# A change to a kernel

A Trainium2 kernel in raw Bass. Each change is traced through the code before it is run; then its result is given, and at the end why.

## The inputs

From the reference program:

~~~python
D_MODEL = 1024
BATCH = 1
SEQ = 512
DEPTH = 1
HEAD_DIM = 64
SB_HEADS = 8
DIL_GROUPS = ((128, 1), (512, 4), (2048, 16))
DIL_KV_HEADS = 4
DIL_Q_HEADS = DIL_KV_HEADS * len(DIL_GROUPS)
D_FF = 2816
ROPE_THETA = 10000.0
RMS_EPS = 1e-6
Q_BLOCK = 128
SB_W = SB_HEADS * HEAD_DIM
DQ_W = DIL_Q_HEADS * HEAD_DIM
DKV_W = DIL_KV_HEADS * HEAD_DIM
IN_SIZES = (SB_W, SB_W, SB_W, DQ_W, DKV_W, DKV_W, 2 * D_MODEL)
IN_WIDTH = SB_W * 3 + DQ_W + 2 * DKV_W + 2 * D_MODEL
kernel_name = "hybrid_stickbreak_dilated_macaron"
_drawn_inputs = setup_inputs
def setup_inputs(seed: int = 0) -> dict:
    key = jax.random.key(seed)
    ks = jax.random.split(key, 20)
    def w(k, shape, fan_in):
        return jax.random.normal(k, shape, jnp.float32) * fan_in ** -0.5
    def gain(k, shape):
        return 1.0 + 0.05 * jax.random.normal(k, shape, jnp.float32)
    L = DEPTH
    return {
        "x": jax.random.normal(ks[0], (BATCH, SEQ, D_MODEL), jnp.float32),
        "g_ffn1": gain(ks[1], (L, D_MODEL)),
        "w1_a": w(ks[2], (L, D_MODEL, D_FF), D_MODEL),
        "w3_a": w(ks[3], (L, D_MODEL, D_FF), D_MODEL),
        "w2_a": w(ks[4], (L, D_FF, D_MODEL), D_FF),
        "g_mix": gain(ks[5], (L, D_MODEL)),
        "w_in": w(ks[6], (L, D_MODEL, IN_WIDTH), D_MODEL),
        "b_gate": 0.01 * jax.random.normal(ks[7], (L, 2 * D_MODEL), jnp.float32),
        "w_sb_out": w(ks[8], (L, SB_W, D_MODEL), SB_W),
        "w_dil_out": w(ks[9], (L, DKV_W, D_MODEL), DKV_W),
        "w_o": w(ks[10], (L, D_MODEL, D_MODEL), D_MODEL),
        "g_ffn2": gain(ks[11], (L, D_MODEL)),
        "w1_b": w(ks[12], (L, D_MODEL, D_FF), D_MODEL),
        "w3_b": w(ks[13], (L, D_MODEL, D_FF), D_MODEL),
        "w2_b": w(ks[14], (L, D_FF, D_MODEL), D_FF),
        "g_final": gain(ks[15], (D_MODEL,)),
    }
def setup_inputs(seed=0):
    import zlib
    import numpy as np
    out = dict(_drawn_inputs(seed))
    spreads = {}
    factors = {'b_gate': 31.981, 'g_ffn2': 3.006}
    for name, (base, spread) in spreads.items():
        noise = np.random.default_rng([zlib.crc32(name.encode()), seed]).standard_normal(out[name].shape)
        drawn = base * np.exp(spread * noise) if base else spread * noise
        out[name] = __import__('jax').numpy.asarray(drawn.astype(out[name].dtype))
    for name, factor in factors.items():
        out[name] = (out[name] * factor).astype(out[name].dtype)
    return out
~~~

## The kernel

This version passes the check below. Parts that the changes do not touch are left out, as marked.

~~~python
from contextlib import ExitStack
import numpy as np
import concourse.bass as bass
from concourse import mybir
P = 128
SEQ = 512
D = 1024
KD = D // P
FF = 2816
NF = FF // P
CHUNKS = ((0, 8), (8, 8), (16, 6))
HD = 64
SB_PAIRS = 4
DL_PAIRS = 2
NG = 3
DIL = 4
BLK = SEQ // P
EPS = 1e-6
NEG = -1e30
RING = 4
FFN_UNITS = 3 * NF + 2
FFN_A = 0
MIX = 2 * NF + len(CHUNKS) * KD
MIX_UNITS = 3 * SB_PAIRS + (NG + 2) * DL_PAIRS
GATE = MIX + MIX_UNITS
END = GATE + KD
# ... lines 27 to 32 stand in the diff
SB_AT = (0, 512, 768)
def chunk_base(base, c):
    return base + sum(2 * n + KD for _, n in CHUNKS[:c])
def unit_width(u):
    for base in (FFN_A, FFN_B):
        for c, (_, n) in enumerate(CHUNKS):
            at = chunk_base(base, c) + 2 * n
            if at <= u < at + KD:
                return n * P
    if END <= u < WO:
        return END_COLS[(u - END) % 3][1]
    return KD * P
def sb_block(i):
    for b, parts in enumerate(SB_BANKS):
        for blk, col in parts:
# ... lines 48 to 91 stand in the diff
FINS = [w for kind, w in MIX_STEPS if kind == "fin"]
def mix_kind(u):
    n = u - MIX
    if n < 3 * SB_PAIRS:
        return ("q", "k", "v")[n % 3], n // 3, 0
    n -= 3 * SB_PAIRS
    g = n % (NG + 2)
    return ("rq" if g < NG else ("rk", "rv")[g - NG]), n // (NG + 2), min(g, NG - 1)
ROPES = [u for u in FINS if mix_kind(u)[0] in ("rq", "rk")]
TURNED = [u for u in FINS if mix_kind(u)[0] not in ("q", "k")]
def build(nc, A, out):
# ... lines 103 to 105 left out
    with ctx:
        def sb(name, shape, dt=F32, where=ctx):
            return where.enter_context(nc.sbuf_tensor(name, shape, dt))
        def sem(name):
            return ctx.enter_context(nc.semaphore(name))
# ... lines 111 to 118 left out
        bias = sb("bias", [P, 2, KD])
# ... lines 120 to 124 left out
        identf = sb("identf", [P, P])
        tri = sb("tri", [P, P], F32R)
        negones = sb("negones", [P, P], F32R)
        identb = sb("identb", [P, P], BF16)
        mask_sb = sb("mask_sb", [P, P], BF16)
        mask_g0 = sb("mask_g0", [P, DIL, SEQ], BF16)
        mask_g12 = sb("mask_g12", [P, 2 * P], BF16)
# ... lines 132 to 139 stand in the diff
            hid_hi = sb("hid_hi", [P, 8, SEQ], F32R, ffn)
            hid_lo = sb("hid_lo", [P, 8, SEQ], F32R, ffn)
            gate = sb("gate", [P, 2, SEQ], F32, ffn)
            act_gate = sb("act_gate", [P, 2, SEQ], F32, ffn)
            up = sb("up", [P, 2, SEQ], F32, ffn)
            prod = sb("prod", [P, 2, SEQ], F32, ffn)
            trif = prod[:, 1, 0:P]
        with ExitStack() as mix:
            ys_hi = sb("ys_hi", [P, SB_PAIRS, SEQ], F32R, mix)
            ys_lo = sb("ys_lo", [P, SB_PAIRS, SEQ], F32R, mix)
            yd_hi = sb("yd_hi", [P, DL_PAIRS, SEQ], F32R, mix)
            yd_lo = sb("yd_lo", [P, DL_PAIRS, SEQ], F32R, mix)
            with ExitStack() as att:
                raw = sb("raw", [P, 2, SEQ], F32, att)
                with ExitStack() as s:
# ... lines 155 to 157 left out
                    sv_lo = sb("sv_lo", [P, 2, BLK, P], F32R, s)
                pT_hi = sb("pT_hi", [P, DIL, SEQ], F32R, att)
                pT_lo = sb("pT_lo", [P, DIL, SEQ], F32R, att)
                prob = sb("prob", [P, 1, 6 * P], F32, att)
                dq_hi = [None, None]
                dq_lo, dk_hi, dk_lo, dv_hi, dv_lo = ([None, None] for _ in range(5))
                def dl_buffers(jp, where):
                    dq_hi[jp] = sb(f"dq_hi{jp}", [P, NG, SEQ], F32R, where)
# ... lines 166 to 173 stand in the diff
                    sk_hi = sb("sk_hi", [P, 2, SEQ], F32R, s)
                    sk_lo = sb("sk_lo", [P, 2, SEQ], F32R, s)
                    sv_hi = sb("sv_hi", [P, 2, BLK, P], F32R, s)
                dl_buffers(1, att)
                with ExitStack() as s:
                    dl_buffers(0, s)
                gsb = sb("gsb", [P, KD, SEQ], F32, att)
# ... lines 181 to 185 left out
        acc = [ctx.enter_context(nc.psum_tensor(f"acc{i}", [P, SEQ], F32)) for i in range(RING)]
        bank = [ctx.enter_context(nc.psum_tensor(f"bank{i}", [P, SEQ], F32)) for i in range(4)]
# ... lines 188 to 192 left out
        unit_done = sem("unit_done")
# ... lines 194 to 209 left out
        raw_done = sem("raw_done")
        turned = sem("turned")
        rope_step = sem("rope_step")
        op_hi_done = sem("op_hi_done")
        op_lo_done = sem("op_lo_done")
# ... lines 215 to 219 left out
        a_done = sem("a_done")
        a_hi_done = sem("a_hi_done")
        a_split = sem("a_split")
        pv_done = sem("pv_done")
        ys_hi_done = sem("ys_hi_done")
        ys_done = sem("ys_done")
# ... lines 226 to 238 stand in the diff
        merge_step = sem("merge_step")
        mg_hi_done = sem("mg_hi_done")
        mg_lo_done = sem("mg_lo_done")
        y_ready = sem("y_ready")
        out_stored = sem("out_stored")
        N_CONST = 10
        def reads(u0, i):
            n = len([u for u in range(u0 % RING, u0, RING) if not MIX <= u < GATE])
            return n + i
        block = ctx.enter_context(nc.Block())
        @block.sync
        def _(sp):
            def load(u0, i, src):
# ... lines 252 to 254 left out
                sp.dma_start(w_raw[:, s, 0:src.shape[-1]], src).then_inc(w_loaded[s], 16)
            def ffn(base, w13, w2, first):
                for c, (f0, n) in enumerate(CHUNKS):
# ... lines 258 to 274 left out
            for t, name in ((bias, "bias"), (cos, "cos"), (sin, "sin"), (rot, "rot"), (identf, "identf"),
                            (trif, "trif"), (identb, "identb"), (mask_sb, "mask_sb"), (mask_g0, "mask_g0"),
                            (mask_g12, "mask_g12")):
                dst = t if name == "trif" else t[:]
                if name[0:4] == "mask" or name == "identb":
                    dst = dst.bitcast(mybir.dt.uint16)
                sp.dma_start(dst, A[name]).then_inc(const_loaded, 16)
            ffn(FFN_A, A["w13a"], A["w2a"], True)
            with sp.Fori(0, (MIX_UNITS - 2) // 4) as i:
                for j in range(4):
                    load(MIX + j, i, A["wmix"][4 * i + j])
            for u in range(GATE - 2, GATE):
                load(u, 0, A["wmix"][u - MIX])
            with sp.Fori(0, KD // 4) as i:
                for j in range(4):
                    load(GATE + j, i, A["wgate"][4 * i + j])
            with sp.Fori(0, KD // 4) as i:
                for j in range(12):
                    c, n = END_COLS[j % 3]
                    load(END + j, 3 * i, A["wend"][4 * i + j // 3, :, c:c + n])
# ... lines 295 to 302 left out
        @block.scalar
        def _(act):
            def split_hi(u0, i, width):
# ... lines 306 to 309 left out
                act.activation(w_hi[:, s, 0:width], w_raw[:, s, 0:width], ACT.Copy).then_inc(whi_done, 1)
            def square(m, n):
                if m >= 3:
                    act.wait_ge(sum_done, (KD - 1) * n + m - 2)
                dst = sq[:, m % 2, :] if m else ssum[:]
                act.activation(dst, x[:, m, :], ACT.Square).then_inc(sq_done, 1)
            def rms(n):
                act.wait_ge(mean_done, n + 1)
                act.activation(mean[:], mean[:], ACT.Sqrt).then_inc(rms_done, 1)
            def up_pair(base, fbase, c, i, tail, n_norm=None):
                for j in (0, 1):
# ... lines 321 to 326 left out
                    act.activation(act_gate[:, j, :], gate[:, j, :], ACT.Silu).then_inc(silu_done, 1)
                    act.wait_ge(prod_done, 2 * i + (fbase + j + 1))
                    act.activation(hid_hi[:, 2 * i + (j + c), :], prod[:, j, :], ACT.Copy).then_inc(hid_hi_done, 1)
            def ffn(base, fb, n_norm, n_next):
                for c, (f0, n) in enumerate(CHUNKS):
# ... lines 332 to 353 left out
                    split_hi(1, 0, KD * P)
            act.preload_act_table_set("silu_and_others")
            ffn(FFN_A, 0, 0, 1)
            for kind, w in MIX_STEPS:
                if kind == "Ua":
                    split_hi(w + 2, 0, unit_width(w + 2))
# ... lines 360 to 366 stand in the diff
                                   bias=hbias[:, 0, w - GATE:w - GATE + 1]).then_inc(gate_done, 1)
                elif kind == "fin":
                    what, pair, g = mix_kind(w)
                    n = w - MIX
                    if what in "qk":
                        act.wait_ge(raw_done, n + 1)
                        dst = (sq_hi if what == "q" else sk_hi)[:, pair % 2, :]
                        src = raw[:, w % 2, :]
                    elif what in ("rq", "rk"):
                        act.wait_ge(rope_step, 3 * (ROPES.index(w) + 1))
                        dst = dq_hi[pair][:, g, :] if what == "rq" else dk_hi[pair][:]
                        src = roped[:]
                    else:
                        act.wait_ge(turned, TURNED.index(w) + 1)
                        if what == "v":
# ... lines 382 to 389 stand in the diff
                    if what == "v" and pair >= 2:
                        act.wait_ge(pv_done, 2 * pair - 2)
                    if what == "rq" and g == 0 and pair == 1:
                        act.wait_ge(pv_done, 2 * SB_PAIRS)
                    act.activation(dst, src, ACT.Copy).then_inc(op_hi_done, 1)
                elif kind == "scores":
                    for b in range(3):
# ... lines 397 to 401 left out
                        act.activation(e, bank[b][:, 0:SB_WIDTH[b]], ACT.Abs).then_inc(soft_step, 1)
                        act.wait_ge(soft_step, 3 * t + 1)
                        act.activation(e, e, ACT.Exp, scale=-1.0).then_inc(soft_step, 1)
                        act.wait_ge(soft_step, 3 * t + 2)
                        act.activation(e, e, ACT.Ln, bias=1.0).then_inc(soft_step, 1)
                elif kind == "suffix":
                    for b in range(3):
                        act.wait_ge(suffix_done, 3 * w + b + 1)
                        act.activation(ebuf[:, SB_AT[b]:SB_AT[b] + SB_WIDTH[b]], bank[b][:, 0:SB_WIDTH[b]],
                                       ACT.Exp).then_inc(a_done, 1)
                elif kind == "y":
                    rows = slice(HD * (w % 2), HD * (w % 2) + HD)
                    act.wait_ge(pv_done, w + 1)
                    act.activation(ys_hi[rows, w // 2, :], bank[3][rows, :], ACT.Copy).then_inc(ys_hi_done, 1)
                elif kind == "dscores":
                    n = DIL * w[0] + w[1]
# ... lines 418 to 426 stand in the diff
                    act.wait_ge(pt_turned, n + 1)
                    if r == 0 and j:
                        act.wait_ge(dpv_done, j)
                    act.activation(pT_hi[:, :, r * P:(r + 1) * P], bank[2][:].rearrange("p (b c) -> p b c", b=DIL),
# ... lines 431 to 438 stand in the diff
                    split_hi(v, 0, unit_width(v))
                    m = 4 * i + j // 3
                    if j % 3 == 0:
                        act.wait_ge(acc_read[(END + j) % RING], reads(END + j, 3 * i) + 1)
                        act.activation(gdl[:, j // 3 % 2, :], gdl[:, j // 3 % 2, :], ACT.Tanh, scale=0.5,
                                       bias=hbias[:, 1, m:m + 1]).then_inc(gate_done, 1)
                    if j % 3 == 2:
                        act.wait_ge(merge_step, m + 1)
                        act.activation(mg_hi[:, m, :], part[:, 0, :], ACT.Copy, scale=0.5).then_inc(mg_hi_done, 1)
# ... lines 448 to 454 left out
        @block.vector
        def _(dve):
            def split_lo(u0, i, width):
# ... lines 458 to 461 left out
                dve.tensor_tensor(w_lo[:, s, 0:width], w_raw[:, s, 0:width], w_hi[:, s, 0:width].bitcast(F32),
                                  ALU.subtract).then_inc(wlo_done, 1)
            def prep(m, n):
                g = gains[:, n, m:m + 1]
                dve.tensor_scalar(xg_hi[:, m, :], x[:, m, :], g, None, ALU.mult).then_inc(xg_hi_done, 1)
                dve.wait_ge(xg_hi_done, KD * n + m + 1)
                dve.scalar_tensor_tensor(xg_lo[:, m, :], x[:, m, :], g, xg_hi[:, m, :].bitcast(F32),
                                         ALU.mult, ALU.subtract).then_inc(xg_lo_done, 1)
            def add_square(m, n):
                if m:
# ... lines 472 to 474 left out
                    dve.tensor_tensor(ssum[:], ssum[:], sq[:, m % 2, :], ALU.add).then_inc(sum_done, 1)
            def norm(n):
                dve.wait_ge(sumsq_done, n + 1)
                dve.tensor_scalar(mean[:], bank[0][:], 1.0 / D, EPS, ALU.mult, ALU.add).then_inc(mean_done, 1)
                dve.wait_ge(rms_done, n + 1)
                dve.reciprocal(rstd[:], mean[:]).then_inc(rstd_done, 1)
                dve.wait_ge(rstd_done, n + 1)
            def up_pair(base, fbase, c, i, tail, n_norm=None):
                for j in (0, 1):
# ... lines 484 to 486 left out
                    if n_norm is not None and j == 0:
                        norm(n_norm)
                    for t, dst in ((0, gate), (1, up)):
                        s = (u + t) % RING
                        dve.wait_ge(unit_done, 4 * i + (u + t + 1))
                        dve.tensor_tensor(dst[:, j, :], acc[s][:], rstd[:], ALU.mult).then_inc(acc_read[s], 1)
                    dve.wait_ge(silu_done, 2 * i + (fbase + j + 1))
                    dve.wait_ge(acc_read[s], reads(u + 1, i) + 1)
                    dve.tensor_tensor(prod[:, j, :], act_gate[:, j, :], up[:, j, :], ALU.mult).then_inc(prod_done, 1)
                    dve.wait_ge(hid_hi_done, 2 * i + (fbase + j + 1))
                    dve.tensor_tensor(hid_lo[:, 2 * i + (j + c), :], prod[:, j, :],
                                      hid_hi[:, 2 * i + (j + c), :].bitcast(F32), ALU.subtract).then_inc(hid_lo_done, 1)
            def update_x(u, m, scale):
                s = u % RING
                dve.wait_ge(unit_done, u + 1)
                dve.scalar_tensor_tensor(x[:, m, :], acc[s][:], scale, x[:, m, :], ALU.mult,
                                         ALU.add).then_inc(acc_read[s], 1)
                return s, reads(u, 0)
            def ffn(base, fb, n_norm, n_next):
                for c, (f0, n) in enumerate(CHUNKS):
# ... lines 507 to 526 left out
            def take_out(w):
                what, pair, g = mix_kind(w)
                if w - 2 >= MIX:
                    dve.wait_ge(op_lo_done, w - 2 - MIX + 1)
                dve.wait_ge(unit_done, w + 1)
                if what == "q":
                    dve.scalar_tensor_tensor(raw[:, w % 2, :], acc[w % RING][:], HD ** -0.5, rstd[:], ALU.mult,
                                             ALU.mult).then_inc(raw_done, 1)
                elif what == "rv":
                    dve.tensor_tensor(raw[:, w % 2, :].rearrange("c (r p) -> c p r", r=DIL),
                                      acc[w % RING][:].rearrange("c (p r) -> c p r", r=DIL),
                                      rstd[:].rearrange("c (p r) -> c p r", r=DIL), ALU.mult).then_inc(raw_done, 1)
                else:
                    dve.tensor_tensor(raw[:, w % 2, :], acc[w % RING][:], rstd[:], ALU.mult).then_inc(raw_done, 1)
# ... lines 541 to 545 left out
                prep(k, 0)
                add_square(k, 0)
                if k == 3:
                    split_lo(1, 0, KD * P)
            dve.wait_ge(const_loaded, 16 * N_CONST)
            dve.tensor_scalar(hbias[:], bias[:], 0.5, None, ALU.mult).then_inc(hbias_made, 1)
            dve.memset(negones[:].bitcast(F32), -1.0).then_inc(consts_made, 1)
# ... lines 553 to 572 stand in the diff
                    n = w - MIX
                    fin = n + 1
                    src = raw[:, w % 2, :]
                    if what in "qk":
                        hi, lo = (sq_hi, sq_lo) if what == "q" else (sk_hi, sk_lo)
                        dve.wait_ge(op_hi_done, fin)
                        dve.tensor_tensor(lo[:, pair % 2, :], src, hi[:, pair % 2, :].bitcast(F32),
                                          ALU.subtract).then_inc(op_lo_done, 1)
                    elif what in ("rq", "rk"):
# ... lines 582 to 589 stand in the diff
                        dve.wait_ge(rope_step, t + 2)
                        dve.tensor_tensor(roped[:].rearrange("c (r p) -> c p r", r=DIL),
                                          rope1[:].rearrange("c (p r) -> c p r", r=DIL),
                                          rope2[:].rearrange("c (p r) -> c p r", r=DIL),
                                          ALU.add).then_inc(rope_step, 1)
                        hi = dq_hi[pair][:, g, :] if what == "rq" else dk_hi[pair][:]
                        lo = dq_lo[pair][:, g, :] if what == "rq" else dk_lo[pair][:]
                        dve.wait_ge(rope_step, t + 3)
                        dve.wait_ge(op_hi_done, fin)
                        dve.tensor_tensor(lo, roped[:], hi.bitcast(F32), ALU.subtract).then_inc(op_lo_done, 1)
                    elif what == "v":
                        dve.wait_ge(op_hi_done, fin)
                        dve.tensor_tensor(sv_lo[:, pair % 2, :, :],
                                          acc[w % RING][:].rearrange("p (b c) -> p b c", b=BLK),
# ... lines 604 to 612 stand in the diff
                        cols = slice(SB_AT[b], SB_AT[b] + SB_WIDTH[b])
                        dve.wait_ge(soft_step, 3 * t + 3)
                        dve.scalar_tensor_tensor(ebuf[:, cols], bank[b][:, 0:SB_WIDTH[b]], 0.0, ebuf[:, cols],
                                                 ALU.max, ALU.add).then_inc(sp_step, 1)
                        dve.wait_ge(sp_step, 2 * t + 1)
                        if w:
                            dve.wait_ge(pv_done, w)
                        dve.tensor_copy(spA_hi[:, cols], ebuf[:, cols]).then_inc(sp_step, 1)
                        dve.wait_ge(sp_step, 2 * t + 2)
                        dve.tensor_tensor(spA_lo[:, cols], ebuf[:, cols], spA_hi[:, cols].bitcast(F32),
                                          ALU.subtract).then_inc(sp_split, 1)
                elif kind == "suffix":
                    for b in range(3):
                        t = 3 * w + b
                        cols = slice(SB_AT[b], SB_AT[b] + SB_WIDTH[b])
# ... lines 628 to 631 left out
                        dve.tensor_tensor(spA_lo[:, cols], ebuf[:, cols], spA_hi[:, cols].bitcast(F32),
                                          ALU.subtract).then_inc(a_split, 1)
                elif kind == "y":
                    rows = slice(HD * (w % 2), HD * (w % 2) + HD)
                    dve.wait_ge(ys_hi_done, w + 1)
                    dve.tensor_tensor(ys_lo[rows, w // 2, :], bank[3][rows, :], ys_hi[rows, w // 2, :].bitcast(F32),
                                      ALU.subtract).then_inc(ys_done, 1)
# ... lines 639 to 678 stand in the diff
                    s = u % RING
                    m = 4 * i + j // 3
                    split_lo(v, 0, unit_width(v))
                    dve.wait_ge(unit_done, 12 * i + (u + 1))
                    if j % 3 == 0:
                        dve.tensor_tensor(gdl[:, j // 3 % 2, :], acc[s][:], rstd[:], ALU.mult).then_inc(acc_read[s], 1)
                    elif j % 3 == 1:
                        if m:
                            dve.wait_ge(mg_lo_done, m)
                        dve.scalar_tensor_tensor(part[:, 0, :], gsb[:, m, :], 1.0, acc[s][:], ALU.add,
                                                 ALU.mult).then_inc(acc_read[s], 1)
                    else:
                        dve.wait_ge(gate_done, m + (KD + 1))
                        dve.scalar_tensor_tensor(part[:, 1, :], gdl[:, j // 3 % 2, :], 1.0, acc[s][:], ALU.add,
                                                 ALU.mult).then_inc(acc_read[s], 1)
                        dve.wait_ge(acc_read[s], reads(u, 3 * i) + 1)
                        dve.wait_ge(acc_read[(u - 1) % RING], reads(u - 1, 3 * i) + 1)
                        dve.tensor_tensor(part[:, 0, :], part[:, 0, :], part[:, 1, :], ALU.add).then_inc(merge_step, 1)
                        dve.wait_ge(merge_step, m + 1)
                        dve.wait_ge(mg_hi_done, m + 1)
                        dve.scalar_tensor_tensor(mg_lo[:, m, :], part[:, 0, :], 0.5, mg_hi[:, m, :].bitcast(F32),
                                                 ALU.mult, ALU.subtract).then_inc(mg_lo_done, 1)
            for m in range(KD):
                split_lo(WO + m + 2, 0, KD * P)
                s, before = update_x(WO + m, m, 1.0)
                dve.wait_ge(acc_read[s], before + 1)
                prep(m, 2)
                add_square(m, 2)
            ffn(FFN_B, NF, 2, 3)
            norm(3)
# ... lines 709 to 723 stand in the diff
                pe.matmul(o, w_h, r_h, start=first, stop=False, skip_group_check=check)
                pe.matmul(o, w_h, r_l, start=False, stop=False, skip_group_check=check)
                return pe.matmul(o, w_l, r_h, start=False, stop=last, skip_group_check=check)
            def bank_free(u0, i):
                last = u0 - RING
                if last < 0:
                    return
                if not MIX <= last < GATE:
                    pe.wait_ge(acc_read[u0 % RING], reads(u0, i))
                    return
                kind = mix_kind(last)[0]
                if kind in ("q", "k"):
                    pe.wait_ge(raw_done, last - MIX + 1)
                elif kind in ("rq", "rk"):
                    pe.wait_ge(rope_step, 3 * ROPES.index(last) + 2)
                else:
                    pe.wait_ge(op_lo_done, last - MIX + 1)
            def unit(u0, i, rhs, ks, before=None, half=None):
                s = u0 % RING
                n = len(ks)
                lo, hi = {None: (0, n), 0: (0, n // 2), 1: (n // 2, n)}[half]
                if half != 1:
                    pe.wait_ge(wlo_done, 4 * i + (u0 + 1))
                    bank_free(u0, i)
                for k in range(lo, hi):
# ... lines 749 to 751 left out
                    mm = product(acc[s][:], w_hi[:, s, k * P:(k + 1) * P], w_lo[:, s, k * P:(k + 1) * P], r_h, r_l,
                                 k == 0, k == n - 1)
                if half != 0:
                    mm.then_inc(unit_done, 1)
# ... lines 756 to 758 left out
            def norm(n):
                pe.wait_ge(sum_done, (KD - 1) * (n + 1))
                pe.matmul(bank[0][:], ones[:], ssum[:], start=True, stop=True).then_inc(sumsq_done, 1)
            def ffn(base, fb, n_norm):
                for c, (f0, n) in enumerate(CHUNKS):
                    u = chunk_base(base, c)
                    lo = 0
                    if c == 0:
                        lo = 1
                        unit(u, 0, xg, K8, lambda k: pe.wait_ge(xg_lo_done, KD * n_norm + k + 1))
                        norm(n_norm)
# ... lines 770 to 782 left out
            for kind, w in MIX_STEPS:
                if kind == "Ua":
                    unit(w, 0, xg, K8, (lambda k: pe.wait_ge(xg_lo_done, KD + k + 1)) if w == MIX else None, half=0)
                elif kind == "Ub":
                    unit(w, 0, xg, K8, (lambda k: pe.wait_ge(xg_lo_done, KD + k + 1)) if w == MIX else None, half=1)
                elif kind == "norm":
                    norm(w)
                elif kind == "fin":
                    what, pair, g = mix_kind(w)
                    if what in "qk":
                        continue
                    pe.wait_ge(raw_done, w - MIX + 1)
                    if what in ("rq", "rk"):
                        pe.matmul(acc[w % RING][:], rot[:], raw[:, w % 2, :], start=True, stop=True).then_inc(turned, 1)
                    else:
                        for b in range(BLK):
                            mm = pe.transpose(acc[w % RING][:, b * P:(b + 1) * P], raw[:, w % 2, b * P:(b + 1) * P],
                                              identf[:])
                        mm.then_inc(turned, 1)
                elif kind == "scores":
                    hp, a = w // 2, w % 2
                    rows = slice(HD * a, HD * a + HD)
                    pe.wait_ge(op_lo_done, 3 * hp + 2)
# ... lines 806 to 809 left out
                    for b, parts in enumerate(SB_BANKS):
                        if w:
                            pe.wait_ge(a_done, 3 * (w - 1) + b + 1)
                        for n, (i, col) in enumerate(parts):
                            o = bank[b][:, col:col + SEQ - P * i]
                            ks = slice(P * i, P * i + P)
                            product(o, sk_hi[rows, hp % 2, ks], sk_lo[rows, hp % 2, ks],
                                    sq_hi[rows, hp % 2, P * i:SEQ], sq_lo[rows, hp % 2, P * i:SEQ],
                                    n == 0, False, True)
                        for i, col in parts:
                            mm = pe.matmul(bank[b][:, col:col + P], identb[:], mask_sb[:], start=False, stop=False,
                                           skip_group_check=True)
                        mm.then_inc(z_done, 1)
                elif kind == "suffix":
                    for b, parts in enumerate(SB_BANKS):
                        need = (2, 2, 3)[b]
                        pe.wait_ge(sp_split, 3 * w + need)
                        for i, col in parts:
                            for j in range(i, BLK):
                                bj, cj = sb_block(j)
                                at = slice(SB_AT[bj] + cj, SB_AT[bj] + cj + SEQ - P * j)
                                o = bank[b][:, col + P * (j - i):col + SEQ - P * i]
                                m = tri if i == j else negones
                                pe.matmul(o, m[:], spA_hi[:, at], start=False, stop=False, skip_group_check=True)
                                mm = pe.matmul(o, m[:], spA_lo[:, at], start=False, stop=True, skip_group_check=True)
                        mm.then_inc(suffix_done, 1)
                elif kind == "pv":
                    hp = w // 2
                    pe.wait_ge(op_lo_done, 3 * hp + 3)
                    pe.wait_ge(a_split, 3 * w + 3)
                    if w:
                        pe.wait_ge(ys_done, w)
                    for i in range(BLK):
                        b, col = sb_block(i)
                        at = slice(SB_AT[b] + col, SB_AT[b] + col + SEQ - P * i)
                        mm = product(bank[3][:, P * i:SEQ], sv_hi[:, hp % 2, i, :], sv_lo[:, hp % 2, i, :],
                                     spA_hi[:, at], spA_lo[:, at], i == 0, i == BLK - 1, True)
                    mm.then_inc(pv_done, 1)
                elif kind == "dscores":
                    j, r = w
                    jp, n = j // 2, DIL * j + r
                    rows = slice(HD * (j % 2), HD * (j % 2) + HD)
                    own = slice(r * P, (r + 1) * P)
                    pe.wait_ge(op_lo_done, 3 * SB_PAIRS + (NG + 2) * jp + NG + 1)
                    if n:
                        pe.wait_ge(p_done, 2 * n)
                    else:
                        pe.wait_ge(a_done, 6 * SB_PAIRS)
                    product(bank[0][:], dq_hi[jp][rows, 0, own], dq_lo[jp][rows, 0, own], dk_hi[jp][rows, :],
                            dk_lo[jp][rows, :], True, False, True)
                    for g in (1, 2):
                        product(bank[1][:, (g - 1) * P:g * P], dq_hi[jp][rows, g, own], dq_lo[jp][rows, g, own],
                                dk_hi[jp][rows, own], dk_lo[jp][rows, own], g == 1, False, True)
                    pe.matmul(bank[0][:], identb[:], mask_g0[:, r, :], start=False, stop=True, skip_group_check=True)
                    pe.matmul(bank[1][:, 0:2 * P], identb[:], mask_g12[:], start=False, stop=True,
                              skip_group_check=True).then_inc(ds_done, 1)
# ... lines 866 to 872 stand in the diff
                        mm = pe.transpose(bank[2][:, b * P:(b + 1) * P], prob[:, 0, b * P:(b + 1) * P], identf[:])
                    mm.then_inc(pt_turned, 1)
                elif kind == "dpv":
# ... lines 876 to 897 stand in the diff
                unit(WO + m, 0, lambda k: (mg_hi[:, k, :], mg_lo[:, k, :]), K8,
                     (lambda k: pe.wait_ge(mg_lo_done, k + 1)) if m == 0 else None)
            ffn(FFN_B, NF, 2)
            norm(3)
def constants():
    half = HD // 2
    inv = (np.float32(10000.0) ** (-np.arange(half, dtype=np.float32) / np.float32(half))).astype(np.float32)
    ang = (np.arange(SEQ, dtype=np.float32)[:, None] * inv[None, :]).astype(np.float32).T
    row = np.arange(P) % half
    d = np.arange(P)
    rot = np.zeros((P, P), np.float32)
    low = d % HD < half
    rot[d[low] + half, d[low]] = -1.0
    rot[d[~low] - half, d[~low]] = 1.0
    i = np.arange(P)
    t = DIL * i[:, None, None, None] + np.arange(DIL)[None, :, None, None]
    s = DIL * i[None, None, None, :] + np.arange(DIL)[None, None, :, None]
# ... lines 915 to 919 left out
    return {
# ... lines 921 to 926 left out
        "mask_sb": bf16_bits(np.where(i[:, None] < i[None, :], 0.0, NEG)),
        "mask_g0": bf16_bits(np.where(ok0, 0.0, NEG)).reshape(P, DIL, SEQ),
        "mask_g12": bf16_bits(np.where(ok12, 0.0, NEG)),
    }
def kernel(**inputs):
# ... lines 932 to 940 left out
    SBT, DQT = SB_PAIRS, NG * DL_PAIRS
    order = []
    for hp in range(SB_PAIRS):
        order += [hp, SBT + hp, 2 * SBT + hp]
    dq, dk = 3 * SBT, 3 * SBT + DQT
    for jp in range(DL_PAIRS):
        order += [dq + DL_PAIRS * g + jp for g in range(NG)] + [dk + jp, dk + DL_PAIRS + jp]
    gate0 = dk + 2 * DL_PAIRS
# ... lines 949 to 951 left out
    arrays = {
        "xT": a["x"][0].T.reshape(KD, P, SEQ).transpose(1, 0, 2),
        "gains": np.stack([cols(a[n].reshape(-1)) for n in ("g_ffn1", "g_mix", "g_ffn2", "g_final")], 1),
        "bias": cols(a["b_gate"][0]).reshape(P, 2, KD),
# ... lines 956 to 962 left out
    A = {n: nc.dram_tensor("in_" + n, v.shape, mybir.dt.from_np(v.dtype), kind="ExternalInput").ap()
         for n, v in arrays.items()}
    out = nc.dram_tensor("out", (P, KD, SEQ), mybir.dt.float32, kind="ExternalOutput").ap()
# ... lines 966 to 969 left out
~~~

## The check

Each version is built for the chip and then run in the instruction-level simulator with its race detector on. The run must end, and the outputs must be finite and agree with the reference within bounds. A version can fail by a data race, a semaphore race, a deadlock, NaN or inf, wrong values, a read of memory that it has not written, or a refusal by the build. The simulator fills memory that was never written with NaN and refuses most reads of bytes that still belong to an earlier tile.

## Change 1, to the kernel above

~~~diff
--- before.py
+++ after.py
@@ -27,6 +27,7 @@
 WO = END + 3 * KD
 FFN_B = WO + KD
 UNITS = FFN_B + 2 * NF + len(CHUNKS) * KD
+DL_FILL = (2, 1, 2, 1, 2, 1, 2, 2, 1, 2, 1, 2, 1, 2, 1, 2)
 END_COLS = ((0, 1024), (1024, 512), (1536, 256))
 SB_BANKS = (((1, 0), (3, 384)), ((2, 0),), ((0, 0),))
 SB_WIDTH = (512, 256, 512)
@@ -48,44 +49,50 @@
             if blk == i:
                 return b, col
 def mix_schedule():
-    sb = lambda hp: [MIX + 3 * hp + n for n in range(3)]
-    dl = lambda jp: [MIX + 3 * SB_PAIRS + (NG + 2) * jp + n for n in range(NG + 2)]
-    q, k, v = sb(0)
-    s = [("Ua", q), ("Ub", q), ("norm", 1), ("Ua", k), ("Ub", k), ("fin", q), ("Ua", v), ("Ub", v), ("fin", k)]
-    late = v
-    for hp in range(SB_PAIRS):
-        a, b = 2 * hp, 2 * hp + 1
-        s.append(("scores", a))
-        if hp:
-            s.append(("y", a - 1))
-        s.append(("fin", late))
-        if hp < SB_PAIRS - 1:
-            q, k, v = sb(hp + 1)
-            s += [("Ua", q), ("Ub", q), ("suffix", a), ("Ua", k), ("pv", a), ("scores", b), ("y", a),
-                  ("Ub", k), ("fin", q), ("Ua", v), ("suffix", b), ("Ub", v), ("fin", k), ("pv", b)]
-            late = v
-        else:
-            u = dl(0)
-            s += [("Ua", u[0]), ("Ub", u[0]), ("suffix", a), ("Ua", u[1]), ("Ub", u[1]), ("fin", u[0]), ("pv", a),
-                  ("scores", b), ("y", a), ("Ua", u[2]), ("Ub", u[2]), ("fin", u[1]), ("suffix", b),
-                  ("Ua", u[3]), ("Ub", u[3]), ("fin", u[2]), ("pv", b), ("y", b), ("Ua", u[4]), ("Ub", u[4]),
-                  ("fin", u[3]), ("fin", u[4])]
-    fill = []
-    for n, u in enumerate(dl(1)):
-        fill += [[("Ua", u)], [("Ub", u)] + ([("fin", u - 1)] if n else [])]
-    fill[-1].append(("fin", dl(1)[-1]))
-    gates = [[(half, u)] for u in range(GATE, END) for half in ("Ua", "Ub")]
-    for j in range(2 * DL_PAIRS):
-        for r in range(DIL):
-            s.append(("dscores", (j, r)))
-            if r == 1 and j:
-                s.append(("dy", j - 1))
-            src = fill if j < 2 else gates
-            for _ in range(2 if j >= 2 or r % 4 == 0 else 1):
-                if src:
-                    s += src.pop(0)
-            s.append(("dturn", (j, r)))
-        s.append(("dpv", j))
+    s = []
+    held = []
+    halves = [(half, u) for u in range(MIX, END) for half in ("Ua", "Ub")]
+    def fill(n):
+        for _ in range(n):
+            half, u = halves.pop(0)
+            s.append((half, u))
+            if half == "Ua" and MIX < u <= GATE:
+                s.append(("fin", u - 1))
+            if half == "Ub" and u >= GATE:
+                held.append(u)
+        if ("dpv", 1) in s:
+            while held:
+                s.append(("gate", held.pop(0)))
+    fill(2)
+    s.append(("norm", 1))
+    fill(4)
+    s.append(("scores", 0))
+    for h in range(2 * SB_PAIRS):
+        wide = h // 2 == SB_PAIRS - 1
+        fill(3 if wide else 2)
+        if h:
+            s.append(("y", h - 1))
+        s.append(("suffix", h))
+        fill(2 if wide else 1)
+        s.append(("scores", h + 1) if h + 1 < 2 * SB_PAIRS else ("dscores", (0, 0)))
+        s.append(("pv", h))
+    blocks = 2 * DL_PAIRS * DIL
+    for n in range(blocks):
+        j, r = n // DIL, n % DIL
+        fill(DL_FILL[n])
+        if n == 0:
+            s.append(("y", 2 * SB_PAIRS - 1))
+        if r == 0 and j:
+            s.append(("dpv", j - 1))
+        s.append(("dadd", (j, r)))
+        s.append(("dturn", (j, r)))
+        if n + 1 < blocks:
+            s.append(("dscores", ((n + 1) // DIL, (n + 1) % DIL)))
+        s.append(("dlo", (j, r)))
+        if r == 0 and j:
+            s.append(("dy", j - 1))
+    s.append(("dpv", 2 * DL_PAIRS - 1))
+    fill(len(halves))
     s.append(("dy", 2 * DL_PAIRS - 1))
     return s
 MIX_STEPS = mix_schedule()
@@ -132,8 +139,8 @@
         rope1 = sb("rope1", [P, SEQ])
         rope2 = sb("rope2", [P, SEQ])
         roped = sb("roped", [P, SEQ])
-        rmax = sb("rmax", [P, 2, 4])
-        mean, rden, yraw = rope1, rope1, rope2
+        stats = sb("stats", [P, 2, 8])
+        mean = rope1
         with ExitStack() as ffn:
             ssum = sb("ssum", [P, SEQ], F32, ffn)
             sq = sb("sq", [P, 2, SEQ], F32, ffn)
@@ -166,8 +173,8 @@
                     dq_lo[jp] = sb(f"dq_lo{jp}", [P, NG, SEQ], F32R, where)
                     dk_hi[jp] = sb(f"dk_hi{jp}", [P, SEQ], F32R, where)
                     dk_lo[jp] = sb(f"dk_lo{jp}", [P, SEQ], F32R, where)
-                    dv_hi[jp] = sb(f"dv_hi{jp}", [P, DIL, 3, HD], F32R, where)
-                    dv_lo[jp] = sb(f"dv_lo{jp}", [P, DIL, 3, HD], F32R, where)
+                    dv_hi[jp] = sb(f"dv_hi{jp}", [P, DIL, P], F32R, where)
+                    dv_lo[jp] = sb(f"dv_lo{jp}", [P, DIL, P], F32R, where)
                 with ExitStack() as s:
                     sq_hi = sb("sq_hi", [P, 2, SEQ], F32R, s)
                     sq_lo = sb("sq_lo", [P, 2, SEQ], F32R, s)
@@ -226,13 +233,11 @@
         ds_done = sem("ds_done")
         max_step = sem("max_step")
         p_done = sem("p_done")
-        psum_step = sem("psum_step")
+        p_step = sem("p_step")
         pt_turned = sem("pt_turned")
         pt_hi_done = sem("pt_hi_done")
         pt_split = sem("pt_split")
-        dv_ones = sem("dv_ones")
         dpv_done = sem("dpv_done")
-        dy_step = sem("dy_step")
         yd_hi_done = sem("yd_hi_done")
         yd_done = sem("yd_done")
         gate_done = sem("gate_done")
@@ -360,7 +365,7 @@
                 elif kind == "norm":
                     rms(w)
                     act.preload_act_table_set("natural_log_exp_and_others")
-                elif kind == "Ub" and w >= GATE:
+                elif kind == "gate":
                     act.wait_ge(acc_read[w % RING], reads(w, 0) + 1)
                     act.wait_ge(hbias_made, 1)
                     act.activation(gsb[:, w - GATE, :], gsb[:, w - GATE, :], ACT.Tanh, scale=0.5,
@@ -382,8 +387,8 @@
                             dst = sv_hi[:, pair % 2, :, :]
                             src = acc[w % RING][:].rearrange("p (b c) -> p b c", b=BLK)
                         else:
-                            dst = dv_hi[pair][:, :, 0:3:2, :]
-                            src = acc[w % RING][:].rearrange("p (b h c) -> p b h c", b=BLK, h=2)
+                            dst = dv_hi[pair][:]
+                            src = acc[w % RING][:].rearrange("p (b c) -> p b c", b=DIL)
                     if what == "q" or what == "k":
                         if pair >= 2 and what == "q":
                             act.wait_ge(z_done, 3 * (2 * pair - 2))
@@ -418,9 +423,12 @@
                     act.wait_ge(max_step, 3 * (n + 1))
                     if n:
                         act.wait_ge(pt_turned, n)
+                    else:
+                        act.wait_ge(pv_done, 2 * SB_PAIRS)
                     for c, b, wd in ((0, 0, SEQ), (SEQ, 1, 2 * P)):
                         act.activation(prob[:, 0, c:c + wd], bank[b][:, 0:wd], ACT.Exp,
-                                       bias=rmax[:, n % 2, 2:3], scale=HD ** -0.5).then_inc(p_done, 1)
+                                       bias=stats[:, n % 2, 2:3], scale=HD ** -0.5,
+                                       accum_out=stats[:, n % 2, 3 + b:4 + b]).then_inc(p_done, 1)
                 elif kind == "dturn":
                     j, r = w
                     n = DIL * j + r
@@ -431,8 +439,10 @@
                                    ACT.Copy).then_inc(pt_hi_done, 1)
                 elif kind == "dy":
                     rows = slice(HD * (w % 2), HD * (w % 2) + HD)
-                    act.wait_ge(dy_step, 2 * w + 2)
-                    act.activation(yd_hi[rows, w // 2, :], yraw[rows, :], ACT.Copy).then_inc(yd_hi_done, 1)
+                    act.wait_ge(dpv_done, w + 1)
+                    act.activation(yd_hi[rows, w // 2, :].rearrange("c (p r) -> c r p", r=DIL),
+                                   bank[3][rows, :].rearrange("c (r p) -> c r p", r=DIL),
+                                   ACT.Copy).then_inc(yd_hi_done, 1)
             for i in range(KD // 4):
                 for j in range(12):
                     v = END + 12 * i + j + 2
@@ -553,20 +563,19 @@
             dve.tensor_copy(tri[:], trif).then_inc(consts_made, 1)
             dve.wait_ge(consts_made, 3)
             ffn(FFN_A, 0, 0, 1)
-            heads_out = 0
             for kind, w in MIX_STEPS:
                 if kind == "Ua":
                     split_lo(w + 2, 0, unit_width(w + 2))
                 elif kind == "norm":
                     norm(w)
                     take_out(MIX)
-                elif kind == "Ub" and w >= GATE:
+                elif kind == "gate":
                     dve.wait_ge(unit_done, w + 1)
                     dve.wait_ge(dpv_done, 2)
                     dve.tensor_tensor(gsb[:, w - GATE, :], acc[w % RING][:], rstd[:],
                                       ALU.mult).then_inc(acc_read[w % RING], 1)
                 elif kind == "Ub":
-                    if w != MIX:
+                    if MIX < w < GATE:
                         take_out(w)
                 elif kind == "fin":
                     what, pair, g = mix_kind(w)
@@ -582,8 +591,7 @@
                         t = 3 * ROPES.index(w)
                         if t:
                             dve.wait_ge(op_lo_done, n)
-                        if heads_out:
-                            dve.wait_ge(yd_done, heads_out)
+                        dve.wait_ge(raw_done, fin)
                         dve.tensor_tensor(rope1[:], src, cos[:], ALU.mult).then_inc(rope_step, 1)
                         dve.wait_ge(turned, TURNED.index(w) + 1)
                         dve.tensor_tensor(rope2[:], acc[w % RING][:], sin[:], ALU.mult).then_inc(rope_step, 1)
@@ -604,9 +612,8 @@
                                           sv_hi[:, pair % 2, :, :].bitcast(F32), ALU.subtract).then_inc(op_lo_done, 1)
                     else:
                         dve.wait_ge(op_hi_done, fin)
-                        dve.tensor_tensor(dv_lo[pair][:, :, 0:3:2, :],
-                                          acc[w % RING][:].rearrange("p (b h c) -> p b h c", b=BLK, h=2),
-                                          dv_hi[pair][:, :, 0:3:2, :].bitcast(F32), ALU.subtract).then_inc(op_lo_done, 1)
+                        dve.tensor_tensor(dv_lo[pair][:], acc[w % RING][:].rearrange("p (b c) -> p b c", b=DIL),
+                                          dv_hi[pair][:].bitcast(F32), ALU.subtract).then_inc(op_lo_done, 1)
                 elif kind == "scores":
                     for b in range(3):
                         t = 3 * w + b
@@ -639,40 +646,43 @@
                 elif kind == "dscores":
                     j, r = w
                     n = DIL * j + r
-                    t = rmax[:, n % 2, :]
+                    t = stats[:, n % 2, :]
                     dve.wait_ge(ds_done, n + 1)
                     dve.tensor_reduce(t[:, 0:1], bank[0][:], AX.X, ALU.max).then_inc(max_step, 1)
                     dve.tensor_reduce(t[:, 1:2], bank[1][:, 0:2 * P], AX.X, ALU.max).then_inc(max_step, 1)
                     dve.wait_ge(max_step, 3 * n + 2)
                     dve.tensor_scalar(t[:, 2:3], t[:, 0:1], t[:, 1:2], -HD ** -0.5, ALU.max,
                                       ALU.mult).then_inc(max_step, 1)
+                elif kind == "dadd":
+                    j, r = w
+                    n = DIL * j + r
+                    t = stats[:, n % 2, :]
                     own = prob[:, 0, r * P:(r + 1) * P]
                     dve.wait_ge(p_done, 2 * n + 2)
-                    dve.tensor_tensor(own, own, prob[:, 0, SEQ:SEQ + P], ALU.add).then_inc(psum_step, 1)
-                    dve.wait_ge(psum_step, 2 * n + 1)
-                    dve.tensor_tensor(own, own, prob[:, 0, SEQ + P:SEQ + 2 * P], ALU.add).then_inc(psum_step, 1)
-                elif kind == "dturn":
+                    dve.tensor_tensor(t[:, 5:6], t[:, 3:4], t[:, 4:5], ALU.add).then_inc(p_step, 1)
+                    dve.wait_ge(p_step, 5 * n + 1)
+                    dve.reciprocal(t[:, 6:7], t[:, 5:6]).then_inc(p_step, 1)
+                    dve.wait_ge(p_step, 5 * n + 2)
+                    dve.tensor_scalar(prob[:, 0, 0:SEQ], prob[:, 0, 0:SEQ], t[:, 6:7], None,
+                                      ALU.mult).then_inc(p_step, 1)
+                    for g in (1, 2):
+                        dve.wait_ge(p_step, 5 * n + 2 + g)
+                        dve.scalar_tensor_tensor(own, prob[:, 0, SEQ + (g - 1) * P:SEQ + g * P], t[:, 6:7], own,
+                                                 ALU.mult, ALU.add).then_inc(p_step, 1)
+                elif kind == "dlo":
                     j, r = w
                     n = DIL * j + r
+                    if r == 0 and j:
+                        dve.wait_ge(dpv_done, j)
                     dve.wait_ge(pt_hi_done, n + 1)
                     dve.tensor_tensor(pT_lo[:, :, r * P:(r + 1) * P], bank[2][:].rearrange("p (b c) -> p b c", b=DIL),
                                       pT_hi[:, :, r * P:(r + 1) * P].bitcast(F32), ALU.subtract).then_inc(pt_split, 1)
                 elif kind == "dy":
                     rows = slice(HD * (w % 2), HD * (w % 2) + HD)
-                    if w:
-                        dve.wait_ge(yd_done, w)
-                    heads_out = w + 1
-                    dve.wait_ge(dpv_done, w + 1)
-                    other = slice(HD * (1 - w % 2), HD * (1 - w % 2) + HD)
-                    dve.reciprocal(rden[rows, :], bank[3][other, :]).then_inc(dy_step, 1)
-                    dve.wait_ge(dy_step, 2 * w + 1)
-                    dve.tensor_tensor(yraw[rows, :].rearrange("c (p r) -> c r p", r=DIL),
-                                      bank[3][rows, :].rearrange("c (r p) -> c r p", r=DIL),
-                                      rden[rows, :].rearrange("c (r p) -> c r p", r=DIL), ALU.mult).then_inc(dy_step, 1)
-                    dve.wait_ge(dy_step, 2 * w + 2)
                     dve.wait_ge(yd_hi_done, w + 1)
-                    dve.tensor_tensor(yd_lo[rows, w // 2, :], yraw[rows, :], yd_hi[rows, w // 2, :].bitcast(F32),
-                                      ALU.subtract).then_inc(yd_done, 1)
+                    natural = lambda t: t[rows, w // 2, :].rearrange("c (p r) -> c r p", r=DIL)
+                    dve.tensor_tensor(natural(yd_lo), bank[3][rows, :].rearrange("c (r p) -> c r p", r=DIL),
+                                      natural(yd_hi).bitcast(F32), ALU.subtract).then_inc(yd_done, 1)
             for i in range(KD // 4):
                 for j in range(12):
                     u, v = END + j, END + 12 * i + j + 2
@@ -709,15 +719,6 @@
             for m in range(KD):
                 dve.scalar_tensor_tensor(x[:, m, :], x[:, m, :], gains[:, 3, m:m + 1], rstd[:], ALU.mult,
                                          ALU.mult).then_inc(y_ready, 1)
-        @block.gpsimd
-        def _(pool):
-            for jp in range(DL_PAIRS):
-                if jp == 0:
-                    pool.wait_ge(raw_done, 1)
-                else:
-                    pool.wait_ge(pv_done, 2 * SB_PAIRS)
-                pool.memset(dv_hi[jp][:, :, 1, :].bitcast(F32), 1.0).then_inc(dv_ones, 1)
-                pool.memset(dv_lo[jp][:, :, 1, :].bitcast(F32), 0.0).then_inc(dv_ones, 1)
         @block.tensor
         def _(pe):
             def product(o, w_h, w_l, r_h, r_l, first, last, check=False):
@@ -866,7 +867,7 @@
                 elif kind == "dturn":
                     j, r = w
                     n = DIL * j + r
-                    pe.wait_ge(psum_step, 2 * n + 2)
+                    pe.wait_ge(p_step, 5 * n + 5)
                     if n:
                         pe.wait_ge(pt_split, n)
                     for b in range(DIL):
@@ -876,22 +877,22 @@
                     jp = w // 2
                     pe.wait_ge(op_lo_done, 3 * SB_PAIRS + (NG + 2) * (jp + 1))
                     pe.wait_ge(pt_split, DIL * (w + 1))
-                    pe.wait_ge(dv_ones, 2 * (jp + 1))
                     if w:
                         pe.wait_ge(yd_done, w)
                     else:
                         pe.wait_ge(ys_done, 2 * SB_PAIRS)
                     for b in range(DIL):
-                        h = slice(w % 2, w % 2 + 2)
-                        mm = product(bank[3][:], dv_hi[jp][:, b, h, :], dv_lo[jp][:, b, h, :],
+                        mm = product(bank[3][:], dv_hi[jp][:, b, :], dv_lo[jp][:, b, :],
                                      pT_hi[:, b, :], pT_lo[:, b, :], b == 0, b == DIL - 1)
                     mm.then_inc(dpv_done, 1)
-            pe.wait_ge(yd_done, 2 * DL_PAIRS)
             ys = lambda k: (ys_hi[:, k, :], ys_lo[:, k, :])
             yd = lambda k: (yd_hi[:, k, :], yd_lo[:, k, :])
             with pe.Fori(0, KD // 4) as i:
                 for j in range(0, 12, 3):
                     unit(END + j, 3 * i, xg, K8)
+                    if j == 0:
+                        pe.wait_ge(ys_done, 2 * SB_PAIRS)
+                        pe.wait_ge(yd_done, 2 * DL_PAIRS)
                     unit(END + j + 1, 3 * i, ys, K8[0:SB_PAIRS])
                     unit(END + j + 2, 3 * i, yd, K8[0:DL_PAIRS])
             for m in range(KD):
~~~

### Trace

1. Hunks in order.
   - `DL_FILL` holds 16 fill counts.
   - `mix_schedule` is rewritten: `scores h+1` before `pv h`, a separate `gate` kind, and `dadd` and `dlo` split out.
   - `rmax` becomes `stats [P,2,8]`; `rden` and `yraw` go.
   - `dv_hi/lo` shrink from `[P,4,3,64]` to `[P,4,128]`.
   - `p_step` replaces `psum_step`; `dv_ones` and `dy_step` go.
   - Act: `gate` kind, plain dv copy, a `pv_done` wait before the first Exp, `accum_out`, and `dy` read from `bank[3]`.
   - DVE: gate, rope wait, dv, `dadd`, `dlo`, `dy`.
   - The gpsimd block goes.
   - PE: `p_step` wait, dpv operands, and `ys_done`/`yd_done` waits moved into the END loop.

2. Does the schedule emit every half? MIX=68, GATE=90, END=98, so 60 halves. The head part uses 2+4, then 6 heads × 3 and 2 × 5: 34. `DL_FILL` sums to 25, and `fill(len(halves))` takes the last, Ub97. `fin u-1` follows Ua u for u=69..90, so the fins run 68..89 in order. The counters that depend on that order keep their meaning.

3. Stick-breaking operands.
   - Head 0: Ua71, fin70, Ub71, suffix 0, Ua72, fin71, scores 1, pv 0. `pv 0` needs `op_lo_done` 3, met by fin70.
   - `scores 2` needs 5; fin72 sits in head 1's first fill.
   - `scores 4` needs 8 (fin75, head 3); `pv 4` needs 9 (fin76, head 4); `scores 6` needs 11 (fin78, head 5); `pv 6` needs 12 (fin79).
   - `dscores(0,0)` needs 12+0+3+1=16, and fin83 gives 16 just before it.
   All producers are earlier steps.

4. Can `scores h+1` before `pv h` corrupt or block? Banks 0..2 are guarded by `pe.wait_ge(a_done, 3 * (w - 1) + b + 1)`. DVE overwrites `spA_hi` only after `dve.wait_ge(pv_done, w)`; PE reaches `pv h` without needing anything from DVE's `scores h+1`, because `a_split` comes from the earlier suffix. `pv h` waits `ys_done` h, from y(h-1), placed before suffix h. Act's waits ahead of Abs are left out; either `a_split` or `pv_done` would be reachable.

5. Reuse of sq/sk/sv. fin74 (pair 2 q) waits `z_done` 6, meaning scores 0 and 1, issued in earlier steps. fin76 waits `pv_done` 2 and sits in head 4. fin77 needs `z_done` 12, which scores 3 provides. fin85, writing `dq_hi[1]`, waits `pv_done` 8.

6. Overlays. The stick set sq, sk, sv_hi takes 20480 bytes. One dl set is now 6144·2+2048·2+2048·2=20480, so pair 1 covers exactly that and pair 0 starts beyond it. `gsb` (16384) covers pair 0's dq and dk. It is written after `dve.wait_ge(dpv_done, 2)`, when pair 0's scores are finished. `pT_hi`, `pT_lo` and `prob` total 19456 over the earlier group, `prob` plausibly over `sv_lo`. Could the early `dscores(0,0)` Exp overwrite what `pv 7` reads? `act.wait_ge(pv_done, 2 * SB_PAIRS)` precedes it, and PE's `pv 7` does not depend on that Exp. The END buffers' allocation lines are left out.

7. Dilated fills. n=0: Ua85, fin84, Ub85, y7. n=4: Ua88, fin87, Ub88, dpv 0. n=6: Ub89, Ua90, fin89. n=7: Ub90, Ua91. n=8: Ub91, dpv 1. n=9: Ua92, Ub92, gates 90 to 92. n=11: Ub93, Ua94, gate 93. Could Ua94 block on `acc[2]` before gate 90 reads it? Gate 90 is at n=9, while Ua94 is at n=11. At Ua90 the bank's last user is 86, roped at n=2; Ua93 needs fin89, at n=6. `dscores(2,0)` needs 21, which fin88 at n=5 gives; dpv 2 needs 22, from fin89.

8. Handshake of a block. Act Exp n gives `p_done` 2n+2. DVE `dadd` increments `p_step` five times: sum waited by 5n+1, reciprocal by 5n+2, scale by 5n+3, first add by 5n+4, second to 5n+5. PE waits 5n+5: 5 for n=0, 40 for n=7, 80 for n=15. Transposes write `bank[2]` after `pt_split` n, from `dlo n-1`, which DVE issues before `dadd n`. PE `dscores n+1` waits `p_done` 2(n+1), so both Exps have read banks 0 and 1, and each Exp followed the reductions by `max_step`. Act Exp n+1 overwrites `prob` after `pt_turned` n+1.

9. `stats` slots. Column 2 is DVE's; columns 3 and 4 are written by Act through `3 + b`, b=0,1; 5 and 6 by DVE. Block n+2 reuses the slot: its Act write waits `pt_turned` n+2, after `dadd n` has read. DVE's column 2 write follows `p_done` 2n+2, so the bias read is over. The accumulator sums results along the free dimension, which the Trainium skill's ScalarE activation tables page describes; whether `accum_out` starts each instruction at zero is not stated, and a fresh sum is its ordinary meaning.

10. Values. Queries are on `prob`'s partitions, so a `[P,1]` reciprocal scales a row. Row total = sum over bank 0 plus bank 1's 256 columns, the denominator the ones columns used to give. `own` becomes own·r + g1·r + g2·r. Masked entries are zero and each query keeps its own key, so the total is positive. The weight operand is now [v0 v1], 128 columns; head w%2 lands on `rows`, the same partitions as before. Nothing reads the ones column now, so dropping the memsets leaves no unwritten read.

11. `pT` and `bank[3]`. dpv j-1 is issued at (j,0) before that block's transposes. Act `dturn` has `dpv_done, j`, and `dlo` gains the same wait before `pT_lo`. dpv w waits `yd_done` w, and dy(w-1) lies four blocks earlier. For `dy`, Act reads `bank[3]` after `dpv_done`, DVE after `yd_hi_done`, so the two engines do not collide there. DVE has one PSUM input and one SBUF input starting at the same partition, which is legal. Both halves use the same (r p) to (p r) mapping, and the bitcast keeps the element size.

12. Rope. `rope1` and `rope2` lose the dilated output as a second user, so dropping the `yd_done` wait exposes nothing. `mean` still shares `rope1`, and norm(1)'s reciprocal is waited by `rstd_done`. The previous rope's reads are covered by `op_lo_done, n`.

13. END. Unit 98 now precedes `yd_done` 4. It reads `xg` and writes `acc[2]` under `acc_read`. Might DVE's `gdl` write hit live attention bytes? DVE has passed dy 3, whose `yd_hi_done` 4 implies every dpv finished. Both waits precede the ys and yd units. For `gsb[0]`, gate 90's Tanh lies far ahead of the Act increments DVE has waited for. Gate 97 precedes dy 3 on both queues, and j=2's `gate_done` wait covers the rest.

14. Weighing: no fault was found. The riskiest access is the early first write of `prob` over stick-breaking data, closed by the added `pv_done` wait; next are the per-row sums in `stats`, closed by `p_done` and `pt_turned`. Small remaining doubts are the omitted allocation and Act wait lines. The forecast is that the version passes.

Verdict before the run: it passes the check (chance of passing: 87 in 100).

### Result

The version passed the check.

## Why change 1 passed

A near version failed with a data race:

~~~text
RaceCondition: Single-core race (core 0)
READ(raw) without proper synchronization with prior op WRITE(raw) which is DVE instruction #378, but this READ is only synchronized with DVE instructions through #374.
Prior Instruction I-2940 : DVE TensorTensor wait:S[unit_done]>=81 out=[dt.float32@raw_set:[[1024, 128], [1, 512]]] in=[dt.float32@acc0_set:[[512, 128], [1, 512]], dt.float32@rstd_set:[[512, 128], [1, 512]]] op=AluOpType.mult  update:S[raw_done]++1
Current Instruction I-2944 : DVE TensorTensor out=[dt.float32@rope1_set:[[512, 128], [1, 512]]] in=[dt.float32@raw_set:[[1024, 128], [1, 512]], dt.float32@cos_set:[[512, 128], [1, 512]]] op=AluOpType.mult  update:S[rope_step]++1
~~~

From that version to this one:

~~~diff
--- before.py
+++ after.py
@@ -424,4 +424,6 @@
                     if n:
                         act.wait_ge(pt_turned, n)
+                    else:
+                        act.wait_ge(pv_done, 2 * SB_PAIRS)
                     for c, b, wd in ((0, 0, SEQ), (SEQ, 1, 2 * P)):
                         act.activation(prob[:, 0, c:c + wd], bank[b][:, 0:wd], ACT.Exp,
@@ -590,4 +592,5 @@
                         if t:
                             dve.wait_ge(op_lo_done, n)
+                        dve.wait_ge(raw_done, fin)
                         dve.tensor_tensor(rope1[:], src, cos[:], ALU.mult).then_inc(rope_step, 1)
                         dve.wait_ge(turned, TURNED.index(w) + 1)
~~~

The easiest place to break is the first rope. The new schedule puts `fin` 80 directly after Ub 80 and Ua 81, so on DVE `take_out(80)` writes `raw` and `rope1` reads it with no suffix between. `dve.wait_ge(raw_done, fin)` orders the pair: w = 80, fin = 13.

The near version lacked that line. Its message names the pair: the write with `unit_done>=81` (w = 80), and the `cos` multiply, synchronized only through #374 when the write is #378. `turned` is waited only after this read.

Before the change, suffix lay between for w = 80 (likely cover through `a_hi_done`, whose lines are left out). For later ropes except w = 85, `fin` w-1 followed Ub w, so `dve.wait_ge(op_lo_done, n)` covered the write. For w = 85, `fin` 84 came before Ub 85, and the likely cover was the `max_step` wait of `dscores` (0,1), which lay between. Now `fin` w-1 precedes Ub w and that wait proves too little. The message supplies the checker's rule. The Trainium skill's VectorE page says the DRAIN does not make a same-engine read-after-write safe.

The other added line, `act.wait_ge(pv_done, 2 * SB_PAIRS)`, keeps the first Exp out of bytes `pv` 7 may still read, since PE issues `dscores` (0,0) first. Its absence alone was not run.

On a chip. No chip run of this version is shown, and a pass in the simulator leaves that open.

The trace in hindsight. The forecast was right, but its deciding steps skip the near version's fault. Step 1 lists a "rope wait"; step 12 covers only the dropped `yd_done` wait, `mean` in `rope1` and "The previous rope's reads", and no step tests the new read of `raw` behind `take_out`. Step 14 ranks the early `prob` write first; the only race shown is on `raw`. Step 6 closes the `prob` overlay soundly with the `pv_done` wait. The recounts hold: 34 + 25 + 1 = 60 halves, 20480 bytes per set, `p_step` 5n+5. Step 1 is wrong on one detail: the `yd_done` wait moved into the END loop, but the `ys_done` wait there is new, and the one in `dpv` stays. The pass settles, in the simulator, step 9's guess about a fresh `accum_out` sum and the left-out lines behind steps 4, 6 and 13. Step 10's own-key claim rested on left-out mask lines.

To carry over. When a schedule change moves a consumer nearer its producer on the same DVE queue, recheck which wait covers that read: one on an earlier operation's semaphore, such as `op_lo_done, n`, may no longer postdate the write.
